# A change to a kernel

A Trainium2 kernel in raw Bass. Each change is traced through the code before it is run; then its result is given, and at the end why.

## The inputs

From the reference program:

~~~python
D_MODEL = 1024
BATCH = 1
SEQ = 512
DEPTH = 2
CHUNK = 64
N_META = 16
BLOCK = 128
HEAD_DIM = 64
ROPE_THETA = 10000.0
RMS_EPS = 1e-6
NEG_INF = -1e30
SWA_HEADS = 8
SWA_KV_HEADS = 2
SWA_GROUP = SWA_HEADS // SWA_KV_HEADS
SWA_WINDOW = 128
SWA_WINDOW_CHUNKS = SWA_WINDOW // CHUNK
FOX_HEADS = 8
N_BRANCHES = 2
Q_A = SWA_HEADS * HEAD_DIM
KV_A = SWA_KV_HEADS * HEAD_DIM
QKV_B = FOX_HEADS * HEAD_DIM
SPLIT_SIZES = (Q_A, KV_A, KV_A, QKV_B, QKV_B, QKV_B, FOX_HEADS, N_BRANCHES * D_MODEL)
N_IN = Q_A + 2 * KV_A + 3 * QKV_B + FOX_HEADS + N_BRANCHES * D_MODEL
N_GROUPS = 4
EXPERTS_PER_GROUP = 8
N_EXPERTS = N_GROUPS * EXPERTS_PER_GROUP
TOP_K = 2
EXPERT_FF = 512
MOE_BLOCK = 128
kernel_name = 'hybrid_swa_sink_fox_hmoe_stream'
_drawn_inputs = setup_inputs
def setup_inputs(seed: int = 0) -> dict:
    key = jax.random.key(seed)
    ks = jax.random.split(key, 20)
    f32 = jnp.float32
    D = D_MODEL
    nrm = lambda k, shape, scale: jax.random.normal(k, shape, f32) * scale
    return {
        'x': nrm(ks[0], (BATCH, SEQ, D), 1.0),
        'meta_tokens': nrm(ks[1], (N_META, D), 1.0),
        'norm1_g': 1.0 + nrm(ks[2], (DEPTH, D), 0.02),
        'w_in': nrm(ks[3], (DEPTH, D, N_IN), D ** -0.5),
        'qk_gain': 1.0 + nrm(ks[4], (DEPTH, 4, HEAD_DIM), 0.02),
        'attn_sinks': nrm(ks[5], (DEPTH, SWA_HEADS), 0.5),
        'b_forget': jnp.linspace(1.0, 6.0, FOX_HEADS, dtype=f32)[None, :] + nrm(ks[6], (DEPTH, FOX_HEADS), 0.1),
        'b_merge': nrm(ks[7], (DEPTH, N_BRANCHES * D), 0.02),
        'w_o_swa': nrm(ks[8], (DEPTH, Q_A, D), Q_A ** -0.5),
        'w_o_fox': nrm(ks[9], (DEPTH, QKV_B, D), QKV_B ** -0.5),
        'w_out': nrm(ks[10], (DEPTH, D, D), D ** -0.5),
        'norm2_g': 1.0 + nrm(ks[11], (DEPTH, D), 0.02),
        'w_router_group': nrm(ks[12], (DEPTH, D, N_GROUPS), D ** -0.5),
        'b_router_group': nrm(ks[13], (DEPTH, N_GROUPS), 0.01),
        'w_router_expert': nrm(ks[14], (DEPTH, D, N_EXPERTS), D ** -0.5),
        'b_router_expert': nrm(ks[15], (DEPTH, N_EXPERTS), 0.01),
        'w_exp_gate': nrm(ks[16], (DEPTH, N_EXPERTS, D, EXPERT_FF), D ** -0.5),
        'w_exp_up': nrm(ks[17], (DEPTH, N_EXPERTS, D, EXPERT_FF), D ** -0.5),
        'w_exp_down': nrm(ks[18], (DEPTH, N_EXPERTS, EXPERT_FF, D), EXPERT_FF ** -0.5),
    }
def setup_inputs(seed=0):
    import zlib
    import numpy as np
    out = dict(_drawn_inputs(seed))
    spreads = {}
    factors = {'qk_gain': 2.881,
     'attn_sinks': 64.0,
     'b_merge': 4.521,
     'b_router_group': 3.441,
     'b_router_expert': 3.485}
    for name, (base, spread) in spreads.items():
        noise = np.random.default_rng([zlib.crc32(name.encode()), seed]).standard_normal(out[name].shape)
        drawn = base * np.exp(spread * noise) if base else spread * noise
        out[name] = __import__('jax').numpy.asarray(drawn.astype(out[name].dtype))
    for name, factor in factors.items():
        out[name] = (out[name] * factor).astype(out[name].dtype)
    return out
~~~

## The kernel

This version passes the check below. Parts that the changes do not touch are left out, as marked.

~~~python
from contextlib import ExitStack
import concourse.bass as bass
import numpy as np
from concourse import mybir
F32 = mybir.dt.float32
BF16 = mybir.dt.bfloat16
I32 = mybir.dt.int32
U32 = mybir.dt.uint32
ALU = mybir.AluOpType
ACT = mybir.ActivationFunctionType
AX = mybir.AxisListType.X
P = 128
D = 1024
SEQ = 512
META = 16
POS = SEQ + META
DEPTH = 2
HD = 64
HEADS = 8
KV = 2
CHUNK = 64
NT = SEQ // P
TILES = NT + 1
KC = D // P
# ... lines 25 to 28 left out
W_KV = HEADS * HD
W_QB = W_KV + 2 * KV * HD
# ... lines 31 to 37 left out
FF = 512
FC = FF // P
PAIRS = EXPERTS // 2
CAP = 64
ROUNDS = -(-POS // CAP)
TAB = ROUNDS * P * PAIRS
NOWHERE = 1 << 20
# ... lines 45 to 50 stand in the diff
    def put(name, a):
        a = np.asarray(a, np.float32)
        full = np.zeros((P, a.shape[1]), np.float32)
        full[:a.shape[0]] = a
        at = sum(c.shape[1] for c in cols)
        CONST[name] = (at, a.shape[1])
        cols.append(full)
# ... lines 58 to 66 left out
    inv = np.power(np.float32(THETA), -np.arange(0, HD, 2, dtype=np.float32) / np.float32(HD)).astype(np.float32)
    cos, sin = np.zeros((P, TILES, HD), np.float32), np.zeros((P, TILES, HD), np.float32)
# ... lines 69 to 79 left out
    return np.concatenate(cols, 1)
NCONST = constants().shape[1]
def attention_plan():
    units = [(j, br, h) for j in [NT] + list(range(NT)) for br in (0, 1) for h in range(HEADS)]
    steps, turns, pvs = [], [], 0
    for v in range(len(units) + 6):
        st = {"score": v if v < len(units) else None, "turn": [], "pv": [], "norm": None, "oturn": None}
        if 0 <= v - 2 < len(units):
            j, br, h = units[v - 2]
            if br == 0:
# ... lines 90 to 99 left out
            for n, s in enumerate(sets):
                st["turn"].append(len(turns))
                turns.append({"unit": v - 2, "blocks": s, "first": n == 0, "last": n == len(sets) - 1, "o": None})
        if 0 <= v - 3 < len(units):
            st["pv"] = [n for n, t in enumerate(turns) if t["unit"] == v - 3]
        if 0 <= v - 4 < len(units) and units[v - 4][2] == HEADS - 1:
            st["norm"] = v - 4
        if 0 <= v - 5 < len(units) and units[v - 5][2] == HEADS - 1:
# ... lines 108 to 113 stand in the diff
            turns[n]["pv_count"] = pvs
    return units, steps, turns
def trunk_kernel(nc, x, meta_tokens, norm1_g, w_in, qk_gain, attn_sinks, b_forget, b_merge, w_o_swa, w_o_fox, w_out,
                 norm2_g, w_router_group, b_router_group, w_router_expert, b_router_expert,
                 w_exp_gate, w_exp_up, w_exp_down, const, out):
    ctx = ExitStack()
    with ctx:
        def sb(name, shape, dt=F32):
            return ctx.enter_context(nc.sbuf_tensor(name, shape, dt))
        def sem(name):
            s = ctx.enter_context(nc.semaphore(name))
            sems.append(s)
            return s
        sems = []
        t_dram = nc.dram_tensor("t_rows", (POS, D), F32, kind="Internal").ap()
# ... lines 129 to 135 left out
        cosv = C("cos").rearrange("p (t d) -> p t d", d=HD)
        sinv = C("sin").rearrange("p (t d) -> p t d", d=HD)
# ... lines 138 to 142 left out
        SLOT = 4096
        wslot = [sb(f"wslot{s}", [P, SLOT]) for s in range(6)]
        h = sb("h", [P, TILES, D])
        xT = sb("xT", [P, KC, POS])
        gainb = sb("gainb", [P, D])
        wr = sb("wr", [P, KC, GROUPS + EXPERTS])
        rbias = sb("rbias", [P, GROUPS + EXPERTS])
        hgain = sb("hgain", [P, 4, HD])
        sinks = sb("sinks", [P, HEADS])
        fbias = sb("fbias", [P, HEADS])
        gbias_rows = sb("gbias_rows", [2 * KC, P])
        gbias = sb("gbias", [P, 2 * KC])
        halfneg = sb("halfneg", [P, HEADS])
        small = sb("small", [P, 160])
        qaT = sb("qaT", [P, 4, POS])
        qbT = sb("qbT", [P, 4, POS])
        arena = sb("arena", [P, 4 * POS + TILES * 512])
        kbT = arena[:, 0:4 * POS].rearrange("p (c n) -> p c n", c=4)
        vb = arena[:, 4 * POS:4 * POS + TILES * 512].rearrange("p (t n) -> p t n", t=TILES)
        vbf = arena[:, 4 * POS:4 * POS + TILES * 512]
        mrgT = arena[:, 0:KC * POS].rearrange("p (c n) -> p c n", c=KC)
        kaT = sb("kaT", [P, KV, POS])
        va = sb("va", [P, TILES, KV * HD])
        work = sb("work", [P, 3104])
# ... lines 167 to 172 left out
        kaf = kaT[:, :, :].rearrange("p c n -> p (c n)")
        xn = [qaf[:, 0:D], qaf[:, D:2 * D], kaf[:, 0:D], work[:, 0:D], work[:, 1700:1700 + D]]
        xsq = qbf[:, 0:D]
        sq, qn1, qn2, rot = (work[:, 512 * k:512 * (k + 1)] for k in range(4))
        qnb = work[:, 2048:3072].rearrange("p (b n) -> p b n", b=2)
        PA = work[:, 0:512].rearrange("p (b n) -> p b n", b=2)
# ... lines 179 to 185 stand in the diff
        sg = arena[:, 2048:2560]
        hh = arena[:, 2560:3072]
        hT = arena[:, 3072:3584].rearrange("p (c n) -> p c n", c=FC)
        ysb = arena[:, 3584:4608]
        ss, rstd = small[:, 0:8], small[:, 8:16]
        hss, hr = small[:, 16:24], small[:, 24:32]
# ... lines 192 to 199 left out
        nc3 = sb("nc3", [3 * HEADS, POS], BF16)
        pickb = sb("pickb", [3 * HEADS, HEADS], BF16)
        ps = ctx.enter_context(nc.psum_tensor("ps", [P, 8, 512], F32))
# ... lines 203 to 208 left out
        w_gates = [[sem(f"w_gates{k}_{br}") for br in range(2)] for k in range(4)]
        w_oa, w_ob = sem("w_oa"), sem("w_ob")
        w_o = [sem(f"w_o{k}") for k in range(2)]
# ... lines 212 to 224 left out
        s_prj = sem("s_prj")
# ... lines 226 to 237 left out
        s_S = sem("s_S")
        s_nm = sem("s_nm")
        s_P = sem("s_P")
        s_T = sem("s_T")
        s_Te = [sem(f"s_Te{b}") for b in range(2)]
        s_PV = sem("s_PV")
# ... lines 244 to 250 stand in the diff
        s_res = sem("s_res")
        s_lg = sem("s_lg")
        s_M = sem("s_M")
        s_rank = sem("s_rank")
        s_exl = sem("s_exl")
        s_exd = sem("s_exd")
# ... lines 257 to 281 left out
        def y_tile(i, a):
            if i == NT:
                return arena[0:META, a * D:(a + 1) * D]
            return wslot[4 + i // 2][:, (2 * (i % 2) + a) * D:(2 * (i % 2) + a + 1) * D]
# ... lines 286 to 293 left out
        class Own:
            def __init__(self, eng, s):
                self.eng, self.s, self.n = eng, s, 0
            def link(self, ins):
                self.n += 1
                ins.then_inc(self.s, 1)
                self.eng.wait_ge(self.s, self.n)
# ... lines 301 to 320 left out
        units, steps, turns = attention_plan()
        last_turn = {t["unit"]: n for n, t in enumerate(turns) if t["unit"] is not None}
        oturn_of = {t["o"] // HEADS: n for n, t in enumerate(turns) if t["o"] is not None}
        def block_of(v):
            return v // HEADS
# ... lines 326 to 328 left out
        def keys_of(v):
            j, br, _ = units[v]
            if j == NT:
                return META
            return (COL[j] + P if br else (CHUNK if j else META) + P)
        def score_in(v):
            j, br, _ = units[v]
            at = 512 * (2 + 2 * (v % 2)) + (512 - META if br else 0)
            return psf[0:ROWS[j], at:at + keys_of(v)]
        def prob(v):
            return (PF if units[v][1] else PA)[:, v % 2, :]
        def prob_out(v):
            j, br, _ = units[v]
            n = keys_of(v)
            at = 0 if br else (P - META if j == NT else 2 * P - n)
            return prob(v)[0:ROWS[j], at:at + n]
        def evacuate(eng, copy, n):
            t, b = turns[n], n % 2
            src = ps[:, b, :].rearrange("p (c n) -> p c n", c=4)
            if t["o"] is not None:
                j, br, _ = units[t["o"]]
                return copy((qaT, qbT)[br][:, :, COL[j]:COL[j] + ROWS[j]], src[:, :, 0:ROWS[j]])
            r, nk, nb = ROWS[units[t["unit"]][0]], t["blocks"][0][1], len(t["blocks"])
            before = [m for m in range(n % 2, n, 2) if turns[m]["o"] is None]
            if before:
                eng.wait_ge(s_PV, turns[before[-1]]["pv_count"])
# ... lines 355 to 360 stand in the diff
            n = int(np.prod(shape))
            at = r_n[0]
            r_n[0] += n
            assert r_n[0] <= 2 * D - D + 64
            v = rbuf[:, at:at + n]
            if dt != F32:
                v = v.bitcast(dt)
            names = "abc"[:len(shape)]
            if len(shape) == 1:
                return v
            return v.rearrange("p (" + " ".join(names) + ") -> p " + " ".join(names),
                               **{k: n_ for k, n_ in zip(names[1:], shape[1:])})
# ... lines 373 to 385 left out
        work_M = work[:, 1056:1056 + 2 * TILES * EXPERTS].rearrange("p (a t n) -> p a t n", a=2, t=TILES)
        work_R = work[:, 1376:1376 + 2 * TILES * EXPERTS].rearrange("p (a t n) -> p a t n", a=2, t=TILES)
        def layer(l):
# ... lines 389 to 392 left out
            def load_expert(sp, w, e, s):
                src = w[bass.ds(l, 1), e]
                if w is w_exp_down:
                    sp.dma_start(wslot[s][:, :].rearrange("p (c n) -> p c n", c=FC),
                                 src.rearrange("a b (c p) n -> p (a b c) n", p=P)).then_inc(loaded[s], 16)
                else:
                    sp.dma_start(wslot[s][:, :], src.rearrange("a b (p c) n -> p (a b c n)", p=P)).then_inc(loaded[s], 16)
# ... lines 400 to 404 left out
            def experts_pool(pool):
                token_bound = pool.to_reg(POS - 1)
# ... lines 407 to 416 left out
                def scatter(i, first):
                    if not first:
                        pool.wait_ge(e_scat, 16 * i)
                    pool.tensor_copy(gcol[:, :], tabs[:, slice(0, 1) if first else bass.ds(i, 1), 2:3].bitcast(F32)).then_inc(e_st, 1)
                    pool.wait_ge(e_y, 2 * (i + 1))
                    stage(idx_s, slice(0, 1) if first else bass.ds(i, 1), 1)
# ... lines 423 to 425 left out
                def next_gather(i):
                    pool.wait_ge(e_gath, 16 * (i + 1))
                    pool.wait_ge(e_xgT, i + 1)
                    gather(slice(1, 2) if isinstance(i, int) else bass.ds(i + 1, 1))
                pool.memset(xg, 0.0).then_inc(e_blank, 1)
                pool.wait_ge(e_blank, 1)
                gather(slice(0, 1))
# ... lines 433 to 439 left out
            def experts_tensor(pe):
                def turn_tokens():
                    for c in range(KC):
                        last = pe.transpose(ps[:, 6 + c // 4, (c % 4) * P:(c % 4 + 1) * P], xg[:, c::KC], ident)
                    last.then_inc(e_xgT, 1)
                pe.wait_ge(e_gath, 16)
                turn_tokens()
                with pe.Fori(0, PAIRS) as i:
                    pe.wait_ge(e_xT, 2 * (i + 1))
                    for bank, pair in ((0, (3, 0)), (1, (4, 1))):
                        wa, wb = (wslot[s][:, :].rearrange("p (c n) -> p c n", c=KC) for s in pair)
                        for s in pair:
                            pe.wait_ge(loaded[s], 16 * (i + 1))
                        for c in range(KC):
                            for par, w in ((0, wa), (1, wb)):
                                last = pe.matmul(ps[CAP * par:CAP * (par + 1), bank, :],
                                                 xgT[:, c, CAP * par:CAP * (par + 1)], w[:, c, :],
                                                 start=(c == 0), stop=(c == KC - 1))
                                if c == KC - 1:
                                    last.then_inc(freed[pair[par]], 1)
                    pe.wait_ge(e_h, i + 1)
                    for c in range(FC):
                        last = pe.transpose(ps[:, 4, c * P:(c + 1) * P], hh[:, c * P:(c + 1) * P], ident)
                    last.then_inc(e_hT, 1)
# ... lines 464 to 467 left out
                    for half in range(2):
                        for c in range(FC):
                            for par, s in ((0, 5), (1, 2)):
                                w = wslot[s][:, :].rearrange("p (c n) -> p c n", c=FC)
                                last = pe.matmul(ps[CAP * par:CAP * (par + 1), 2 + half, :],
                                                 hT[:, c, CAP * par:CAP * (par + 1)],
                                                 w[:, c, half * 512:(half + 1) * 512],
                                                 start=(c == 0), stop=(c == FC - 1))
                                if half == 1 and c == FC - 1:
                                    last.then_inc(freed[s], 1)
                    pe.wait_ge(e_gath, 16 * (i + 2))
                    turn_tokens()
            def experts_scalar(act):
                def tokens_out(i):
                    act.wait_ge(e_xgT, i)
                    for k in range(2):
                        act.copy(xgT[:, 4 * k:4 * k + 4, :].rearrange("p c n -> p (c n)"), ps[:, 6 + k, :]).then_inc(e_xT, 1)
# ... lines 485 to 490 left out
            def experts_vector(dve):
                with dve.Fori(0, PAIRS) as i:
                    dve.wait_ge(e_sg, i + 1)
                    dve.wait_ge(freed[1], i + 1)
                    dve.tensor_tensor(hh, sg, ps[:, 1, :], ALU.mult).then_inc(e_h, 1)
# ... lines 496 to 499 left out
                    for half in range(2):
                        dve.tensor_scalar(ysb[:, half * 512:(half + 1) * 512], ps[:, 2 + half, :], gcol[:, 0:1], None,
                                          ALU.mult).then_inc(e_y, 1)
# ... lines 503 to 505 left out
            with nc.Block() as block:
                @block.sync
                def _(sp):
                    w3 = w_in[bass.ds(l, 1)].rearrange("a (p c) n -> p (a c) n", p=P)
                    wo_a = L(w_o_swa).rearrange("a (c p) n -> p (a c) n", p=P)
                    wo_b = L(w_o_fox).rearrange("a (c p) n -> p (a c) n", p=P)
                    wo = L(w_out).rearrange("a (c p) n -> p (a c) n", p=P)
                    def view(s, c):
                        return wslot[s][:, :].rearrange("p (c n) -> p c n", c=c)
# ... lines 515 to 521 left out
                    kvf = wslot[0][:, 0:KC * 264].rearrange("p (c n) -> p c n", c=KC)
                    with sp.If(l > 0):
                        for i in range(1, TILES):
                            load_y(i)
                    sp.dma_start(kvf[:, :, 0:256], w3[:, :, W_KV:W_QB]).then_inc(w_qkv[0], 16)
                    sp.dma_start(kvf[:, :, 256:264], w3[:, :, W_F:W_G]).then_inc(w_f, 16)
                    for c, at in ((1, 0), (2, W_QB), (3, W_KB), (4, W_VB)):
                        if c == 4:
                            sp.wait_ge(s_h, TILES)
                        sp.dma_start(view(c, KC), w3[:, :, at:at + 512]).then_inc(w_qkv[c], 16)
# ... lines 532 to 539 stand in the diff
                        for br in range(2):
# ... lines 541 to 552 stand in the diff
                                sp.dma_start(t_dram[P * k:P * k + ROWS[k], :], xn[k][0:ROWS[k], :]).then_inc(s_tst, 16)
                            continue
                        w, par, _ = next(o for o in ORDER if o[2] == s)
                        sp.wait_ge(*free[s])
                        load_expert(sp, w, slice(par, par + 1), s)
                    experts_sync(sp)
                @block.gpsimd
                def _(pool):
                    own = Own(pool, p_own)
                    with nc.allow_non_contiguous_dma("small parameters"):
                        pool.dma_start(hgain[:, :, :].rearrange("p k n -> p (k n)"),
                                       L(qk_gain).rearrange("a k n -> a (k n)").broadcast_to((P, 4 * HD))).then_inc(s_par, 16)
# ... lines 565 to 573 left out
                    def rsqrt_of_mean(dst, src, n):
                        own.link(pool.tensor_scalar(dst, src, 1.0 / n, EPS, ALU.mult, ALU.add))
                        return pool.tensor_tensor(dst, dst, halfneg[0:dst.shape[0], 0:dst.shape[1]], ALU.pow)
# ... lines 577 to 586 left out
                    for u in range(4 * TILES):
                        c, i = divmod(u, TILES)
                        n = KV if c == 0 else HEADS
                        pool.wait_ge(s_hss, u + 1)
                        rsqrt_of_mean(hr[0:ROWS[i], 0:n], hss[0:ROWS[i], 0:n], HD).then_inc(s_hr, 1)
# ... lines 592 to 605 left out
                def _(act):
# ... lines 607 to 615 left out
                    def turned_out(q):
                        for k in range(TILES):
# ... lines 618 to 622 left out
                            for half in range(2):
                                act.wait_ge(s_tp, 2 * (TILES * q + k) + half + 1)
                                src = ps[:, 2 * q + half, :].rearrange("p (c n) -> p c n", c=4)[:, :, 0:r]
                                act.copy(xT[:, 4 * half:4 * half + 4, COL[k]:COL[k] + r], src).then_inc(s_xT, 1)
                    turned_out(0)
                    def head_out(u):
                        c, i = divmod(u, TILES)
# ... lines 630 to 634 left out
                        act.copy(dst[:, 0:n, COL[i]:COL[i] + r], src).then_inc(s_qTe, 1)
                    for u in range(4 * TILES):
                        c, i = divmod(u, TILES)
                        r, n = ROWS[i], (P if c == 0 else 512)
                        act.wait_ge(s_prj, u + 1)
# ... lines 640 to 652 left out
                    act.copy(gbias[:, :], ps[:, 7, 0:2 * KC]).then_inc(s_gbe, 1)
                    def turn_out(n):
                        t = turns[n]
                        b = n % 2
                        act.wait_ge(s_T, n + 1)
                        evacuate(act, act.copy, n).then_inc(s_Te[b], 1)
                    for v, st in enumerate(steps):
                        if st["score"] is not None:
                            j, br, hd = units[v]
                            r = ROWS[j]
                            act.wait_ge(s_nm, v + 1)
                            if hd >= 2:
                                act.wait_ge(s_T, last_turn[v - 2] + 1)
                            elif v >= 16:
                                act.wait_ge(s_T, last_turn[v - 16 + 6] + 1)
                            act.activation(prob_out(v), score_in(v), ACT.Exp, bias=nm[0:r, v:v + 1],
                                           accum_out=rs[0:r, v:v + 1]).then_inc(s_P, 1)
                        if st["norm"] is not None and units[st["norm"]][1] == 0:
                            n = block_of(st["norm"]) // 2
                            j = units[st["norm"]][0]
                            act.wait_ge(s_skin, n + 1)
                            act.activation(esk[0:ROWS[j], :], den[0:ROWS[j], :], ACT.Exp).then_inc(s_esk, 1)
# ... lines 675 to 687 stand in the diff
                    act.activation(r_dg, r_dg, ACT.Exp).then_inc(s_exd, 1)
                    act.wait_ge(s_exl, 2)
                    act.activation(r_d, r_d, ACT.Exp).then_inc(s_exd, 1)
                    experts_scalar(act)
                @block.tensor
                def _(pe):
                    def turn_norm(q, k):
                        r = ROWS[k]
                        pe.wait_ge(s_xn, TILES * q + k + 1)
                        for half in range(2):
                            n = 2 * k + half
                            if n >= 2:
                                pe.wait_ge(s_xT, 2 * TILES * q + n - 1)
                            for c in range(4):
                                last = pe.transpose(ps[:, 2 * q + half, c * P:c * P + r],
                                                    xn[k][0:r, 4 * half + c::KC], ident[0:r, 0:r])
                            last.then_inc(s_tp, 1)
                    for k in range(TILES):
                        turn_norm(0, k)
                    def turn_heads(u):
                        c, i = divmod(u, TILES)
# ... lines 709 to 712 left out
                        for k in range(KV if c == 0 else 4):
                            last = pe.transpose(ps[:, u % 2, k * P:k * P + r], qnb[0:r, u % 2, k * P:(k + 1) * P],
                                                ident[0:r, 0:r])
                        last.then_inc(s_qT, 1)
                    for c in range(CHUNKS):
                        n = 264 if c == 0 else 512
                        s = c
                        w = wslot[s][:, 0:KC * n].rearrange("p (c n) -> p c n", c=KC)
# ... lines 721 to 723 left out
                        for i in range(TILES):
# ... lines 725 to 729 left out
                            for k in range(KC):
                                last = pe.matmul(ps[0:r, 2 + u % 3, 0:n], xT[:, k, COL[i]:COL[i] + r], w[:, k, :],
                                                 start=(k == 0), stop=(k == KC - 1))
                            last.then_inc(s_prj, 1)
# ... lines 734 to 739 left out
                    for j in range(NT):
# ... lines 741 to 743 left out
                        last = pe.matmul(cps[:, j, :], upto, lf[:, j, :], start=False, stop=True)
                    last.then_inc(s_c, 1)
                    pe.wait_ge(s_par, 16 * 8)
                    pe.transpose(ps[:, 7, 0:2 * KC], gbias_rows[:, :], ident[0:2 * KC, 0:2 * KC]).then_inc(s_gb, 1)
# ... lines 748 to 756 left out
                    def score(v):
                        j, br, hd = units[v]
# ... lines 759 to 761 left out
                        part = slice(HD * (hd % 2), HD * (hd % 2) + HD)
                        b = 2 + 2 * (v % 2)
                        if br == 0:
                            q = qaT[part, hd // 2, COL[j]:COL[j] + r]
                            g = hd // (HEADS // KV)
# ... lines 767 to 772 left out
                        q = qbT[part, hd // 2, COL[j]:COL[j] + r]
                        k = kbT[part, hd // 2, :]
                        pk = pickb[:, hd:hd + 1].broadcast_to((3 * HEADS, r))
                        own_ = META if j == NT else P
                        pe.matmul(ps[0:r, b, 512 - META:512], q, k[:, 0:META], start=True, stop=False)
                        last = pe.matmul(ps[0:r, b, 512 - META:512], pk, nc3[:, 0:META], start=False, stop=(j != NT))
# ... lines 779 to 786 left out
                    def turn(n):
                        t = turns[n]
                        b = n % 2
                        if n >= 2:
                            pe.wait_ge(s_Te[b], n // 2)
                        if t["o"] is not None:
                            r = ROWS[units[t["o"]][0]]
                            pe.wait_ge(s_on, block_of(t["o"]) + 1)
                            for c in range(4):
                                last = pe.transpose(ps[:, b, c * P:c * P + r], osb[0:r, c * P:(c + 1) * P], ident[0:r, 0:r])
                            last.then_inc(s_T, 1)
                            return
                        v = t["unit"]
                        r = ROWS[units[v][0]]
                        pe.wait_ge(s_P, v + 1)
                        src = prob(v)
                        for k, (at, n_k, _) in enumerate(t["blocks"]):
                            last = pe.transpose(ps[0:n_k, b, k * P:k * P + r], src[0:r, at:at + n_k], ident[0:r, 0:r])
                        last.then_inc(s_T, 1)
                    def times_v(n):
                        t = turns[n]
                        b = n % 2
# ... lines 809 to 859 stand in the diff
                        pe.wait_ge(s_xT, 2 * (TILES + k + 1))
                        for c in range(KC):
                            last = pe.matmul(ps[0:r, 4, 36 * k:36 * (k + 1)], xT[:, c, COL[k]:COL[k] + r], wr[:, c, :],
                                             start=(c == 0), stop=(c == KC - 1))
                        last.then_inc(s_lg, 1)
                    pe.wait_ge(s_mrg, 2 * KC)
                    for n in range(2):
                        pe.wait_ge(w_o[n], 16)
                    for i in range(TILES):
                        r = ROWS[i]
                        for half in range(2):
                            xu = 2 * i + half
# ... lines 872 to 878 stand in the diff
                            last.then_inc(s_wo, 1)
                        if i:
                            normed_and_routed(i - 1)
                    normed_and_routed(TILES - 1)
                    pe.wait_ge(s_M, 1)
                    for i in range(TILES):
# ... lines 885 to 888 left out
                    for i in range(TILES):
                        r = ROWS[i]
                        last = pe.matmul(ps[:, 5, 160:192], onesb[0:r, :], Mb[0:r, i, :], start=(i == 0), stop=(i == NT))
                    last.then_inc(s_rank, 1)
                    experts_tensor(pe)
                @block.vector
                def _(dve):
                    own = Own(dve, d_own)
                    link = own.link
                    def norm(q, k):
                        r = ROWS[k]
                        dve.wait_ge(s_rstd, TILES * q + k + 1)
                        dve.scalar_tensor_tensor(out=xn[k][0:r, :], in0=h[0:r, k, :], scalar=rstd[0:r, k:k + 1],
                                                 in1=gainb[0:r, :], op0=ALU.mult, op1=ALU.mult).then_inc(s_xn, 1)
# ... lines 903 to 916 left out
                    for k in (0, 2):
                        link(dve.tensor_scalar(hgain[:, k, :], hgain[:, k, :], HD ** -0.5, None, ALU.mult))
                    link(dve.memset(frg[:, :, :, :], 0.0))
                    for u in range(CHUNKS * TILES):
                        c, i = divmod(u, TILES)
                        r = ROWS[i]
                        bank = ps[0:r, 2 + u % 3, :]
                        if c == CHUNKS - 1:
                            dve.wait_ge(s_prj, u + 1)
                            dve.tensor_copy(vb[0:r, i, :], bank).then_inc(s_prjfree, 1)
                            continue
                        nh = KV if c == 0 else HEADS
                        n = nh * HD
                        dve.wait_ge(s_sq, u + 1)
                        dve.tensor_reduce(hss[0:r, 0:nh], sq[0:r, 0:n].rearrange("p (h d) -> p h d", d=HD), AX,
                                          ALU.add).then_inc(s_hss, 1)
                        if c == 0:
                            dve.tensor_copy(va[0:r, i, :], bank[:, P:2 * P])
                            link(dve.tensor_copy(frg[0:r, 0, i, :], bank[:, 2 * P:2 * P + HEADS]))
                        dve.wait_ge(s_hr, u + 1)
                        y1 = qn1[0:r, 0:n].rearrange("p (h d) -> p h d", d=HD)
                        y2 = qn2[0:r, 0:n].rearrange("p (h d) -> p h d", d=HD)
                        dve.tensor_tensor(y1, bank[:, 0:n].rearrange("p (h d) -> p h d", d=HD),
                                          hr[0:r, 0:nh].unsqueeze(2).broadcast_to((r, nh, HD)), ALU.mult).then_inc(s_prjfree, 1)
# ... lines 941 to 944 left out
                        gb = hgain[0:r, gk, :].unsqueeze(1).broadcast_to((r, nh, HD))
                        dst = qnb[0:r, u % 2, :]
                        if c >= 2:
                            dve.tensor_tensor(dst.rearrange("p (h d) -> p h d", d=HD), y1, gb, ALU.mult).then_inc(s_qn, 1)
                            continue
                        link(dve.tensor_tensor(y2, y1, gb, ALU.mult))
                        link(dve.tensor_tensor(y1, y2, cosv[0:r, i, :].unsqueeze(1).broadcast_to((r, nh, HD)), ALU.mult))
                        sc = rot[0:r, 0:n].rearrange("p (h d) -> p h d", d=HD)
                        for a, b in ((0, 32), (32, 0)):
                            ins = dve.tensor_tensor(sc[:, :, a:a + 32], y2[:, :, b:b + 32],
                                                    sinv[0:r, i, a:a + 32].unsqueeze(1).broadcast_to((r, nh, 32)), ALU.mult)
                            link(ins)
                        if c == 0:
                            d4 = dst[:, 0:256].rearrange("p (h t d) -> p h t d", t=2, d=HD)
                            dve.tensor_tensor(d4, y1.unsqueeze(2).broadcast_to((r, nh, 2, HD)),
                                              sc.unsqueeze(2).broadcast_to((r, nh, 2, HD)), ALU.add).then_inc(s_qn, 1)
                        else:
                            dve.tensor_tensor(dst.rearrange("p (h d) -> p h d", d=HD), y1, sc, ALU.add).then_inc(s_qn, 1)
                        if u == TILES - 1:
                            z, az = frg[:, 0], frg[:, 1]
                            link(dve.tensor_tensor(z, z, fbias[:, :].unsqueeze(1).broadcast_to((P, TILES, HEADS)), ALU.add))
                            link(dve.tensor_scalar(az, z, -1.0, None, ALU.mult))
# ... lines 967 to 988 left out
                    dve.tensor_scalar(nc3[:, META:POS], ps[0:3 * HEADS, 6, :], -1.0, None, ALU.mult)
                    dve.tensor_scalar(nc3[:, 0:META], ps[0:3 * HEADS, 5, 64:64 + META], -1.0, None, ALU.mult).then_inc(s_ce, 1)
                    dve.wait_ge(s_qT, 4 * TILES)
                    link(dve.memset(PA[:, :, 0:CHUNK], 0.0))
                    for v, st in enumerate(steps):
                        if st["score"] is not None:
                            j, br, hd = units[v]
                            r = ROWS[j]
                            dve.wait_ge(s_S, v + 1)
                            link(dve.tensor_reduce(mx[0:r, v:v + 1], score_in(v), AX, ALU.max))
                            floor = sinks[0:r, hd:hd + 1] if br == 0 else LOWEST
                            dve.tensor_scalar(nm[0:r, v:v + 1], mx[0:r, v:v + 1], floor, -1.0, ALU.max,
                                              ALU.mult).then_inc(s_nm, 1)
                        for n in st["turn"] + ([st["oturn"]] if st["oturn"] is not None else []):
                            if n % 2 == 0:
                                dve.wait_ge(s_T, n + 1)
                                evacuate(dve, dve.tensor_copy, n).then_inc(s_Te[0], 1)
                        if st["norm"] is not None:
                            u = st["norm"]
                            j, br, _ = units[u]
                            r = ROWS[j]
                            v0 = u - HEADS + 1
                            blk = block_of(u)
                            dve.wait_ge(s_nm, u + 1)
                            dve.wait_ge(s_PV, pv_upto(u))
                            if br == 0:
                                dve.tensor_tensor(den[0:r, :], sinks[0:r, :], nm[0:r, v0:v0 + HEADS], ALU.add).then_inc(s_skin, 1)
                                dve.wait_ge(s_esk, blk // 2 + 1)
                                link(dve.tensor_tensor(den[0:r, :], esk[0:r, :], rs[0:r, v0:v0 + HEADS], ALU.add))
                                link(dve.reciprocal(rden[0:r, :], den[0:r, :]))
                            else:
                                link(dve.reciprocal(rden[0:r, :], rs[0:r, v0:v0 + HEADS]))
# ... lines 1021 to 1038 stand in the diff
                        for half in range(2):
                            xu = 2 * i + half
                            hv = h[0:r, i, 512 * half:512 * (half + 1)]
                            dve.wait_ge(s_wo, xu + 1)
                            dve.tensor_tensor(hv, hv, ps[0:r, half, :], ALU.add).then_inc(s_res, 1)
                        if i == 0:
                            dve.wait_ge(s_g2, 16)
# ... lines 1046 to 1048 left out
                    def first_max(src, top, eq, onehot, n):
# ... lines 1050 to 1052 left out
                        link(dve.tensor_tensor(eq, eq, down, ALU.mult))
# ... lines 1054 to 1065 left out
                    link(dve.tensor_tensor(sel4, r_lg[:, :, GROUPS:].rearrange("p t (g e) -> p t g e", g=GROUPS), og4,
                                           ALU.mult))
                    link(dve.tensor_reduce(r_ein, r_sel.rearrange("p t (g e) -> p t e g", g=GROUPS), AX, ALU.add))
                    first_max(r_ein, r_v1, r_w, r_o[0], PER)
                    link(dve.scalar_tensor_tensor(out=r_e2, in0=r_o[0], scalar=LOWEST, in1=r_ein, op0=ALU.mult, op1=ALU.add))
                    first_max(r_e2, r_v2, r_w, r_o[1], PER)
                    dve.tensor_tensor(r_d, r_v2, r_v1, ALU.subtract).then_inc(s_exl, 1)
                    for a in range(2):
                        link(dve.tensor_tensor(work_M[:, a].rearrange("p t (g e) -> p t g e", g=GROUPS), og4,
                                               r_o[a].unsqueeze(2).broadcast_to((P, TILES, GROUPS, PER)), ALU.mult))
# ... lines 1076 to 1081 left out
                    link(dve.tensor_tensor(r_g[0], r_den, r_pg, ALU.mult))
                    link(dve.tensor_tensor(r_g[1], r_g[0], r_d, ALU.mult))
# ... lines 1084 to 1089 left out
                    for a in range(2):
                        link(dve.tensor_tensor(work_R[:, 1], work_M[:, a], work_R[:, 0], ALU.mult))
                        link(dve.tensor_reduce(r_rank, work_R[:, 1], AX, ALU.add))
                        link(dve.tensor_tensor(work_R[:, 1], work_M[:, a], ebase, ALU.mult))
# ... lines 1094 to 1097 left out
                        link(dve.scalar_tensor_tensor(out=r_slot, in0=r_rank, scalar=float(PAIRS), in1=r_at, op0=ALU.mult,
                                                      op1=ALU.add))
                        link(dve.scalar_tensor_tensor(out=slot_at[:, a, :], in0=r_hf, scalar=float(CAP * PAIRS), in1=r_slot,
                                                      op0=ALU.mult, op1=ALU.add))
# ... lines 1102 to 1111 left out
            with nc.If(rounds > 1):
                with nc.Fori(1, rounds) as rnd:
                    with nc.Block() as block:
                        @block.sync
                        def _(sp):
                            for w, par, s in ORDER:
                                load_expert(sp, w, slice(par, par + 1), s)
# ... lines 1119 to 1157 left out
def kernel(**inputs):
# ... lines 1159 to 1163 left out
    args = [nc.dram_tensor(name, a.shape, F32, kind="ExternalInput").ap() for name, a in arrays.items()]
# ... lines 1165 to 1168 left out
~~~

## The check

Each version is built for the chip and then run in the instruction-level simulator with its race detector on. The run must end, and the outputs must be finite and agree with the reference within bounds. A version can fail by a data race, a semaphore race, a deadlock, NaN or inf, wrong values, a read of memory that it has not written, or a refusal by the build. The simulator fills memory that was never written with NaN and refuses most reads of bytes that still belong to an earlier tile.

## Change 1, to the kernel above

~~~diff
--- before.py
+++ after.py
@@ -45,6 +45,9 @@
 YROWS = 2 * TILES * P
 ROWS = [P] * NT + [META]
 COL = [META + P * i for i in range(NT)] + [0]
+EARLY = 24
+FILL = (2, 2, 2, 1, 1)
+HALF = POS // 2
 CONST = {}
 def constants():
     cols = []
@@ -108,6 +111,15 @@
             st["oturn"] = len(turns)
             turns.append({"unit": None, "blocks": None, "o": v - 5})
         steps.append(st)
+    for st in steps:
+        st["fill"], st["fill_out"] = [[], []], None
+    for g in range(EARLY):
+        place, k = 2 * len(units) * g // EARLY, 0
+        for m in FILL:
+            steps[place // 2]["fill"][place % 2] = [(g, k + a) for a in range(m)]
+            k += m
+            place += 1
+        steps[(place - 1) // 2]["fill_out"] = g
     for st in steps:
         for n in st["pv"]:
             pvs += 1
@@ -179,7 +191,7 @@
         PF = work[:, 512:512 + 2 * POS].rearrange("p (b n) -> p b n", b=2)
         PT = work[:, 1568:2592].rearrange("p (b n) -> p b n", b=2)
         osb = work[:, 2592:3104]
-        sig = work[:, 0:4 * 264].rearrange("p (k n) -> p k n", k=4)
+        sig = work[:, 0:4 * HALF].rearrange("p (k n) -> p k n", k=4)
         rbuf = qbf[:, D:2 * D + 64]
         xg = arena[:, 0:D]
         xgT = arena[:, D:2 * D].rearrange("p (c n) -> p c n", c=KC)
@@ -244,7 +256,10 @@
         s_skin = sem("s_skin")
         s_esk = sem("s_esk")
         s_on = sem("s_on")
-        s_gy = sem("s_gy")
+        s_z = sem("s_z")
+        s_zo = [sem(f"s_zo{k}") for k in range(2)]
+        s_gate = sem("s_gate")
+        s_y = sem("s_y")
         s_sig = sem("s_sig")
         s_mrg = sem("s_mrg")
         s_wo = sem("s_wo")
@@ -355,6 +370,12 @@
             return copy(PT[0:nk, b, :].rearrange("p (c n) -> p c n", c=4)[:, 0:nb, 0:r], src[0:nk, 0:nb, 0:r])
         def sig2(w, br):
             return sig[:, 2 * (w % 2) + br, :]
+        def z_at(g):
+            s, k = divmod(g, wslot[0].shape[1] // HALF)
+            return wslot[s][:, HALF * k:HALF * (k + 1)]
+        def fill_out(eng, copy, g):
+            eng.wait_ge(s_z, g + 1)
+            copy(z_at(g), ps[:, 7, 0:HALF]).then_inc(s_zo[g % 2], 1)
         CHUNKS = 5
         r_n = [0]
         def r(shape, dt=F32):
@@ -532,8 +553,6 @@
                     sp.dma_start(view(5, 4), wo_a).then_inc(w_oa, 16)
                     sp.wait_ge(s_xn, TILES)
                     sp.dma_start(gainb[:, :], L(norm2_g).broadcast_to((P, D))).then_inc(s_g2, 16)
-                    sp.wait_ge(s_prj, TILES)
-                    sp.dma_start(view(0, 4), wo_b).then_inc(w_ob, 16)
                     for n in range(4):
                         s = n + 1
                         sp.wait_ge(s_prj, TILES * (s + 1))
@@ -541,12 +560,15 @@
                             dst = wslot[s][:, :].rearrange("p (c b n) -> p c b n", c=KC, b=2)
                             at = W_G + br * D + n * 256
                             sp.dma_start(dst[:, :, br, :], w3[:, :, at:at + 256]).then_inc(w_gates[n][br], 16)
-                    for n in range(2):
-                        sp.wait_ge(s_gy, 16 * (n + 1) - 2)
-                        sp.dma_start(view(n + 1, 4), wo[:, 4 * n:4 * n + 4, :]).then_inc(w_o[n], 16)
-                    free = {3: (s_gy, 16 * 3 - 2), 4: (s_gy, 16 * 4 - 2), 5: (s_gy, 64), 0: (s_gy, 64),
-                            1: (s_wo, 2 * TILES), 2: (s_wo, 2 * TILES)}
-                    for s in (3, 4, 5, 0, None, 1, 2):
+                    sp.wait_ge(s_z, 16)
+                    sp.dma_start(view(2, 4), wo_b).then_inc(w_ob, 16)
+                    sp.wait_ge(s_z, 24)
+                    sp.dma_start(view(3, 4), wo[:, 0:4, :]).then_inc(w_o[0], 16)
+                    sp.wait_ge(s_sig, 16)
+                    sp.dma_start(view(0, 4), wo[:, 4:8, :]).then_inc(w_o[1], 16)
+                    free = {1: (s_sig, EARLY), 4: (s_gate, 4 * KC - EARLY), 5: (s_y, 2 * KC), 2: (s_y, 2 * KC),
+                            3: (s_wo, 2 * TILES), 0: (s_wo, 2 * TILES)}
+                    for s in (1, 4, 5, 2, None, 3, 0):
                         if s is None:
                             for k in range(TILES):
                                 sp.wait_ge(s_xn, TILES + k + 1)
@@ -675,13 +697,20 @@
                         for n in st["turn"] + ([st["oturn"]] if st["oturn"] is not None else []):
                             if n % 2:
                                 turn_out(n)
+                        if st["fill_out"] is not None and st["fill_out"] % 2 == 0:
+                            fill_out(act, act.copy, st["fill_out"])
                     for w in range(2 * KC):
                         n = w // 2
-                        act.wait_ge(s_gy, 4 * w + 2)
+                        if 2 * w < EARLY:
+                            for k in range(2):
+                                act.wait_ge(s_zo[k], w + 1)
+                        else:
+                            act.wait_ge(s_gate, 2 * (w + 1) - EARLY)
                         if w >= 2:
                             act.wait_ge(s_mrg, w - 1)
                         for br in range(2):
-                            act.activation(sig2(w, br), ps[:, 4 * (w % 2) + br, 0:264], ACT.Sigmoid,
+                            z = z_at(2 * w + br) if 2 * w < EARLY else ps[:, 4 * (w % 2) + br, 0:HALF]
+                            act.activation(sig2(w, br), z, ACT.Sigmoid,
                                            bias=gbias[:, br * KC + n:br * KC + n + 1]).then_inc(s_sig, 1)
                     turned_out(1)
                     act.wait_ge(s_exl, 1)
@@ -809,51 +838,63 @@
                         j, br, hd = units[t["unit"]]
                         r = ROWS[j]
                         pe.wait_ge(s_Te[b], n // 2 + 1)
-                        if hd == 0 and t["first"] and block_of(t["unit"]) >= 2:
-                            pe.wait_ge(s_on, block_of(t["unit"]) - 1)
+                        if hd == 0 and t["first"] and block_of(t["unit"]):
+                            pe.wait_ge(s_on, block_of(t["unit"]))
                         for k, (_, n_k, tile) in enumerate(t["blocks"]):
                             vv = va[0:n_k, tile, HD * (hd // 4):HD * (hd // 4) + HD] if br == 0 else \
                                 vb[0:n_k, tile, HD * hd:HD * (hd + 1)]
-                            last = pe.matmul(ps[0:r, 6 + br, HD * hd:HD * (hd + 1)], PT[0:n_k, b, k * P:k * P + r], vv,
+                            last = pe.matmul(ps[0:r, 6, HD * hd:HD * (hd + 1)], PT[0:n_k, b, k * P:k * P + r], vv,
                                              start=(t["first"] and k == 0),
                                              stop=(t["last"] and k == len(t["blocks"]) - 1))
                         last.then_inc(s_PV, 1)
+                    def gate(g, k, out):
+                        n, half, br = g // 4, g // 2 % 2, g % 2
+                        s = 1 + n // 2
+                        if k == 0 and g % 8 < 2:
+                            pe.wait_ge(w_gates[s - 1][br], 16)
+                        wg = wslot[s][:, :].rearrange("p (c b n) -> p c b n", c=KC, b=2)
+                        return pe.matmul(out, wg[:, k, br, P * (n % 2):P * (n % 2) + P],
+                                         xT[:, k, HALF * half:HALF * (half + 1)], start=(k == 0), stop=(k == KC - 1))
+                    def fill(todo):
+                        for g, k in todo:
+                            if k == 0 and g:
+                                pe.wait_ge(s_zo[(g - 1) % 2], (g - 1) // 2 + 1)
+                            ins = gate(g, k, ps[:, 7, 0:HALF])
+                            if k == KC - 1:
+                                ins.then_inc(s_z, 1)
                     for v, st in enumerate(steps):
                         if st["score"] is not None:
                             score(v).then_inc(s_S, 1)
+                        fill(st["fill"][0])
                         for n in st["turn"]:
                             turn(n)
+                        fill(st["fill"][1])
                         for n in st["pv"]:
                             times_v(n)
                         if st["oturn"] is not None:
                             turn(st["oturn"])
                     for b in range(2):
                         pe.wait_ge(s_Te[b], (len(turns) + 1 - b) // 2)
+                        pe.wait_ge(s_zo[b], EARLY // 2)
                     pe.wait_ge(w_oa, 16)
                     pe.wait_ge(w_ob, 16)
                     woA = wslot[5][:, :].rearrange("p (c n) -> p c n", c=4)
-                    woB = wslot[0][:, :].rearrange("p (c n) -> p c n", c=4)
+                    woB = wslot[2][:, :].rearrange("p (c n) -> p c n", c=4)
                     for w in range(2 * KC):
                         n, half = divmod(w, 2)
-                        s = 1 + n // 2
-                        cols = slice(264 * half, 264 * (half + 1))
+                        cols = slice(HALF * half, HALF * (half + 1))
                         bank = 4 * (w % 2)
-                        if n % 2 == 0 and half == 0:
-                            for br in range(2):
-                                pe.wait_ge(w_gates[s - 1][br], 16)
                         if w >= 2:
                             pe.wait_ge(s_mrg, w - 1)
-                        wg = wslot[s][:, :].rearrange("p (c b n) -> p c b n", c=KC, b=2)
-                        for br in range(2):
+                        for br in range(2 if 2 * w >= EARLY else 0):
                             for k in range(KC):
-                                last = pe.matmul(ps[:, bank + br, 0:264], wg[:, k, br, P * (n % 2):P * (n % 2) + P],
-                                                 xT[:, k, cols], start=(k == 0), stop=(k == KC - 1))
-                            last.then_inc(s_gy, 1)
+                                last = gate(2 * w + br, k, ps[:, bank + br, 0:HALF])
+                            last.then_inc(s_gate, 1)
                         for br, (wo_, oT) in enumerate(((woA, qaT), (woB, qbT))):
                             for k in range(4):
-                                last = pe.matmul(ps[:, bank + 2 + br, 0:264], wo_[:, k, n * P:(n + 1) * P],
+                                last = pe.matmul(ps[:, bank + 2 + br, 0:HALF], wo_[:, k, n * P:(n + 1) * P],
                                                  oT[:, k, cols], start=(k == 0), stop=(k == 3))
-                            last.then_inc(s_gy, 1)
+                        last.then_inc(s_y, 1)
                     def normed_and_routed(k):
                         r = ROWS[k]
                         turn_norm(1, k)
@@ -872,7 +913,7 @@
                             if xu >= 2:
                                 pe.wait_ge(s_res, xu - 1)
                             for k in range(KC):
-                                w = wslot[1 + k // 4][:, :].rearrange("p (c n) -> p c n", c=4)
+                                w = wslot[(3, 0)[k // 4]][:, :].rearrange("p (c n) -> p c n", c=4)
                                 last = pe.matmul(ps[0:r, half, :], mrgT[:, k, COL[i]:COL[i] + r],
                                                  w[:, k % 4, 512 * half:512 * (half + 1)], start=(k == 0),
                                                  stop=(k == KC - 1))
@@ -1021,18 +1062,20 @@
                             if blk >= 1:
                                 dve.wait_ge(s_T, oturn_of[blk - 1] + 1)
                             dve.tensor_tensor(osb[0:r, :].rearrange("p (h d) -> p h d", d=HD),
-                                              ps[0:r, 6 + br, :].rearrange("p (h d) -> p h d", d=HD),
+                                              ps[0:r, 6, :].rearrange("p (h d) -> p h d", d=HD),
                                               rden[0:r, :].unsqueeze(2).broadcast_to((r, HEADS, HD)),
                                               ALU.mult).then_inc(s_on, 1)
+                        if st["fill_out"] is not None and st["fill_out"] % 2:
+                            fill_out(dve, dve.tensor_copy, st["fill_out"])
                     for w in range(2 * KC):
                         n, half = divmod(w, 2)
                         bank = 4 * (w % 2)
-                        dve.wait_ge(s_gy, 4 * w + 4)
+                        dve.wait_ge(s_y, w + 1)
                         dve.wait_ge(s_sig, 2 * w + 2)
                         for br in range(2):
-                            ins = dve.tensor_tensor(sig2(w, br), sig2(w, br), ps[:, bank + 2 + br, 0:264], ALU.mult)
+                            ins = dve.tensor_tensor(sig2(w, br), sig2(w, br), ps[:, bank + 2 + br, 0:HALF], ALU.mult)
                             link(ins)
-                        dve.tensor_tensor(mrgT[:, n, 264 * half:264 * (half + 1)], sig2(w, 0), sig2(w, 1),
+                        dve.tensor_tensor(mrgT[:, n, HALF * half:HALF * (half + 1)], sig2(w, 0), sig2(w, 1),
                                           ALU.add).then_inc(s_mrg, 1)
                     for i in range(TILES):
                         r = ROWS[i]
~~~

### Trace

**Step 1. The diff in order.**
- Constants: `EARLY = 24`, `FILL = (2, 2, 2, 1, 1)`, `HALF = 264`.
- `attention_plan`: each step gains `fill` (two lists) and `fill_out`.
- `sig` is written with `HALF`, same size. `s_gy` is replaced by `s_z`, `s_zo[2]`, `s_gate`, `s_y`.
- `z_at` maps early gate sums into `wslot[0]` and `wslot[1]`. `fill_out` copies PSUM bank 7 there.
- Sync: `wo_b` moves to slot 2, `wo` to slots 3 and 0, and the `free` table and its order change.
- Scalar: even `fill_out`s; the sigmoids read `z_at` or PSUM.
- Tensor: PV of both branches now goes to bank 6, with a tighter `s_on` wait. New `gate` and `fill` use bank 7. The merge loop drops its first 24 gate sums.
- Vector: norm reads bank 6; odd `fill_out`s; waits on `s_y`.

**Step 2. Fill schedule.** `len(units)` is 5·2·8 = 80, so `place` starts at 160g//24: 0, 6, 13, 20, ..., 153. Each g uses five places, and starts are at least 6 apart, so no list is overwritten. g=0 ends at place 4, with `fill_out` in step 2. g=1 takes places 6..10, with `fill_out` in step 5. g=23 takes 153..157, ending in step 78 of 86. The k values run 0..7 since FILL sums to 8.

**Step 3. Is bank 7 handed over correctly?** PE at g, k=0 waits `s_zo[(g-1) % 2] >= (g-1)//2+1`. For g=1 that is `s_zo[0]>=1`, for g=2 `s_zo[1]>=1`, for g=23 `s_zo[0]>=12`. Even sums are copied by Scalar and odd ones by Vector, each incrementing its own semaphore. The copy waits `s_z >= g+1`. Bank 7 is therefore alternated with full waits. An accumulation spread over several steps is safe, since PV is now in bank 6 and the turns are in banks 0 and 1; `start` clears bits only in its own bank, as the Trainium skill's PSUM page says.

**Step 4. Do the z tiles overwrite live weights?** 4096//264 = 15, so g 0..14 land in slot 0 and 15..23 in slot 1. Slot 0 held the first projection chunk, whose matmuls precede the fills on PE. Slot 1 holds the weights for g 0..7. The write for g=15 waits `s_z>=16`, which is past those reads. No overlap is left.

**Step 5. Reloads.** Slot 2 serves g 8..15 and is reloaded after `s_z` 16. Slot 3 serves 16..23 and is reloaded after 24. Slot 0 is reloaded after `s_sig` 16, which covers reads of g 0..15. Slot 1 is freed at `s_sig` 24. Slot 4 waits `s_gate` 8: w=12..15 give two each, 8. Slots 5 and 2 wait `s_y` 16, one per w. Slots 3 and 0 wait `s_wo` 10, matching `wslot[(3, 0)[k // 4]]`. The counts agree.

**Step 6. Single PV bank: which step of each engine does the new wait tie together?** PE, in `times_v`, when `hd == 0 and t["first"] and block_of(...)`, waits `s_on >= block`. For block b the first unit is 8b, and `st["pv"]` takes unit v-3, so this occurs in step 8b+3. The increment that brings `s_on` to b is the norm of block b-1, whose last unit is 8b-1. `st["norm"] = v - 4` puts it in the Vector engine's step 8b+3. The wait and its producer are in the same step, so order within the step matters.

PE step 8b+3: score(8b+3), fill, turns of unit 8b+1, fill, then PV of unit 8b.
Vector step 8b+3: max of 8b+3, evacuation of even turns of unit 8b+1, then the norm.

**Step 7. Can the Vector engine reach that norm?** `evacuate` first waits `s_PV` for `turns[before[-1]]["pv_count"]`, the previous non-o turn of the same parity, since they share `PT[:, b]`.

With one turn per unit: the turn n of unit 8b+1 has n-2 in unit 8b-1, whose PV is in PE step 8b+2. That is already issued, so such blocks get through, for example b=1 (unit 8, meta rows, META keys).

With two turns per unit: unit 8b has n-2 and n-1, and unit 8b+1 has n and n+1. The same-parity predecessor is then in unit 8b, whose PV is the one standing behind the new wait.

**Step 8. Does some unit have two turns?** The set-building lines 90-99 are left out. The sizes printed decide it: a turn writes one bank, viewed as four column blocks of 128, and a block has at most 128 keys on partitions. For j=3, br=1, `keys_of` is COL[3]+P = 400+128 = 528, more than 4·128 = 512. At least two turns are needed. `evacuate` also uses one `nk` for a whole set, which suggests that the 16-key meta block stands apart and that earlier fox blocks also split; that is not needed for the finding.

**Step 9. Run b=9 (j=3, br=1, units 72..79), step 75.** Step 74 appended unit 72's turns m and m+1. Step 75 appended unit 73's m+2 and m+3. The o turn of block 8 comes at v-5=71, step 76, so it is not between them. Let X be the PV count before unit 72; turn m has `pv_count` X+1 and m+1 has X+2.
- PE issues the turns m+2 and m+3, then `times_v(m)` waits `s_on>=9`. `s_on` is 8.
- Vector takes the even one of m+2 and m+3. It waits `s_PV` >= X+1 or X+2. `s_PV` is X.
- The norm that would bring `s_on` to 9 stands after that evacuation in Vector's program.
- Scalar's odd evacuation waits on `s_PV` as well and produces no `s_on`.

Both engines wait on each other. The earlier condition `s_on >= block - 1` needed only the norm of step 8b-5, so it did not close this ring. No other increment of `s_on` or `s_PV` appears in the printed code.

**Step 10. Remaining places.** A fill cannot break the ring, because the PE queue is stopped at the wait. Bank 6 reuse is otherwise ordered by that same wait. Gate indexing `n=g//4, half=g//2%2, br=g%2` matches `2*w+br`. No operand breaks an engine rule: the fill copies read PSUM on Scalar and Vector and write SBUF fp32.

**Step 11. Weighing.** The ring of steps 6 to 9 depends only on program order and counts, so it holds on every schedule and is met in the first layer, at the latest at block 9. No race or bad value was found earlier. The forecast is a hang with Tensor waiting on `s_on` and Vector on `s_PV`.

Verdict before the run: it deadlocks (chance of passing: 4 in 100).

### Result

The version deadlocked.

~~~text
DeadlockException: Deadlock detected!
simulate(): machine quiescent with 39 timeline(s) still parked — deadlock:
  core 0 I-1988: parked on SemWait { wait: SyncWait { sync_type: semaphore, id: 167, ant_name: Some("s_on"), wait_mode: sem_ge_imm, wait_value: Some(2), wait_reg: None }, receive_overhead_ns: 29 }
  core 0 I-251: parked on SemWait { wait: SyncWait { sync_type: semaphore, id: 168, ant_name: Some("s_z"), wait_mode: sem_ge_imm, wait_value: Some(16), wait_reg: None }, receive_overhead_ns: 0 }
  core 0 I-4140: parked on SemWait { wait: SyncWait { sync_type: semaphore, id: 164, ant_name: Some("s_PV"), wait_mode: sem_ge_imm, wait_value: Some(18), wait_reg: None }, receive_overhead_ns: 7 }
  core 0 I-472: parked on SemWait { wait: SyncWait { sync_type: semaphore, id: 136, ant_name: Some("s_ss"), wait_mode: sem_ge_imm, wait_value: Some(6), wait_reg: None }, receive_overhead_ns: 35 }
[cut]
~~~

## Trying a fix

Steps 6 to 9 found this ring. `s_on` at 2 is Tensor's wait before unit 16; `s_PV` at 18 fits Vector's evacuation in step 19. It closes at block 2, before block 9. The norm must precede that evacuation. The rest is cut.

~~~diff
--- before.py
+++ after.py
@@ -1041,8 +1041,4 @@
                             dve.tensor_scalar(nm[0:r, v:v + 1], mx[0:r, v:v + 1], floor, -1.0, ALU.max,
                                               ALU.mult).then_inc(s_nm, 1)
-                        for n in st["turn"] + ([st["oturn"]] if st["oturn"] is not None else []):
-                            if n % 2 == 0:
-                                dve.wait_ge(s_T, n + 1)
-                                evacuate(dve, dve.tensor_copy, n).then_inc(s_Te[0], 1)
                         if st["norm"] is not None:
                             u = st["norm"]
@@ -1066,4 +1062,8 @@
                                               rden[0:r, :].unsqueeze(2).broadcast_to((r, HEADS, HD)),
                                               ALU.mult).then_inc(s_on, 1)
+                        for n in st["turn"] + ([st["oturn"]] if st["oturn"] is not None else []):
+                            if n % 2 == 0:
+                                dve.wait_ge(s_T, n + 1)
+                                evacuate(dve, dve.tensor_copy, n).then_inc(s_Te[0], 1)
                         if st["fill_out"] is not None and st["fill_out"] % 2:
                             fill_out(dve, dve.tensor_copy, st["fill_out"])
~~~

In step 8b+3 the norm now needs only products that Tensor issued by step 8b+2, and Scalar's `s_esk`, which Scalar issues before its own evacuations. It then raises `s_on`, and Tensor's products release the evacuations. The counts stay the same. The risk lies in code not reached before the hang: the slot reloads, the early sigmoids over `PA` and `PF`, and first use of bank 7, whose guards are partly in left-out lines. Chance of passing: 85 in 100.

The patched version passed the check.

The run confirms that the order lets the check finish; the patched version was not run on a chip. It cures the ring and keeps the single bank and the fills. In norm steps Vector's even evacuations now stand behind the norm. The forecast's "needs only products" is too narrow: the norm also waits on `s_nm` and, from block 1, on `s_T` for an earlier output turn. That the products of step 8b+2 suffice rests on `pv_upto`, whose lines are left out. The forecast also counted the first use of bank 7 among code not reached before the hang. That is wrong for the fills: sum 0 fills bank 7 in steps 0 to 2, and Tensor stopped in step 19.

## Why change 1 failed

The rule comes from the code: each engine meets its waits in program order, so the norm that frees a bank must not stand behind an evacuation that needs work queued behind that bank. Before the change, `6 + br` alternated two banks and the wait asked for `block_of(t["unit"]) - 1`. On a chip these waits are unsatisfiable too, which the Trainium skill's page on debugging hangs lists as a cause of hangs, so it would hang (not run).

The trace in hindsight. Steps 6 and 7 decided it, and both hold. Recounted and holding: places 0, 6, 13, 20 and 153, fifteen sums in slot 0, `s_gate` 8, `s_wo` 10, and 528 keys for `j=3`. Step 9 worked the ring at block 9, where `keys_of` proves two turns. The first run shows it already at block 2, a sliding-window block (`j=0`, `br=0`) whose 144 keys are consistent with two turns if the 16-key meta block stands apart, as step 8 suggested; the set lines are left out. Step 11's "at the latest at block 9" covers that. The slot reloads and gate sums of steps 3 to 5 lay largely beyond the hang; the patched version ran through them and passed.

To carry over. When two alternating accumulator banks become one and a wait moves one block closer, find the producer's place inside the same pipeline step. Check every wait that stands before it on its engine against work queued behind the new wait, starting with the first block that has several turns per unit.
